# A change to a kernel

A Trainium2 kernel in raw Bass. Each change is traced through the code before it is run; then its result is given, and at the end why.

## The inputs

From the reference program:

~~~python
D_MODEL = 1024
BATCH = 1
SEQ = 256
DEPTH = 2
HEAD_DIM = 64
ROPE_DIM = HEAD_DIM // 4
ROPE_THETA = 500000.0
Q_BLOCK = 128
FOX_HEADS = D_MODEL // (2 * HEAD_DIM)
NSA_HEADS = D_MODEL // (2 * HEAD_DIM)
NSA_KV_GROUPS = 2
NSA_HPG = NSA_HEADS // NSA_KV_GROUPS
CMP_BLOCK = 32
CMP_STRIDE = 16
CMP_HIDDEN = 2 * HEAD_DIM
SLC_BLOCK = 64
SLC_TOPK = 16
WINDOW = 512
DIFF_HEADS = D_MODEL // (2 * HEAD_DIM)
MEM_TOKENS = 256
MEM_HEADS = 4
D_FF = 256 * math.ceil(8 * D_MODEL / 3 / 256)
N_EVEN = (DEPTH + 1) // 2
N_ODD = DEPTH // 2
RMS_EPS = 1e-6
FOX_W = FOX_HEADS * HEAD_DIM
NSA_W = NSA_HEADS * HEAD_DIM
NSA_KV_W = NSA_KV_GROUPS * HEAD_DIM
EVEN_SPLITS = (FOX_W, FOX_W, FOX_W, FOX_HEADS, NSA_W) + (NSA_KV_W,) * 6 + (3 * NSA_HEADS,)
EVEN_IN = sum(EVEN_SPLITS)
MIX_W = FOX_W + NSA_W
DIFF_QK_W = DIFF_HEADS * 2 * HEAD_DIM
DIFF_V_W = DIFF_HEADS * 2 * HEAD_DIM
ODD_IN = 2 * DIFF_QK_W + DIFF_V_W
MEM_W = MEM_HEADS * HEAD_DIM
GRID_W = 64
EPS = 1e-6
NA_HEADS = 8
def setup_inputs(seed=0):
    out = dict(first_inputs(seed))
    for name, value in second_inputs(seed + 1).items():
        if name != "x":
            out[name + "_2"] = value
    return out
def setup_inputs(seed=0):
    import zlib
    import numpy as np
    out = dict(_drawn_inputs(seed))
    spreads = {}
    factors = {'ev_cmp_pos_k': 8.0,
     'ev_cmp_pos_v': 3.152,
     'od_subln_g': 4.622,
     'ffn1_norm_2': 4.678,
     'na_q_norm_2': 8.0,
     'na_k_norm_2': 8.0,
     'na_rpb_2': 26.411,
     'gla_gf_bias_2': 55.808,
     'gla_gb_bias_2': 57.512,
     'gla_out_norm_2': 7.679,
     'mla_cq_norm_2': 8.0,
     'mla_ckv_norm_2': 6.295,
     'mla_q_norm_2': 8.0,
     'mla_k_norm_2': 8.0,
     'ffn2_norm_2': 4.799,
     'gla_gf_up_2': 8.0,
     'gla_gb_up_2': 8.0}
    for name, (base, spread) in spreads.items():
        noise = np.random.default_rng([zlib.crc32(name.encode()), seed]).standard_normal(out[name].shape)
        drawn = base * np.exp(spread * noise) if base else spread * noise
        out[name] = __import__('jax').numpy.asarray(drawn.astype(out[name].dtype))
    for name, factor in factors.items():
        out[name] = (out[name] * factor).astype(out[name].dtype)
    return out
~~~

## The kernel

This version passes the check below. Parts that the changes do not touch are left out, as marked.

~~~python
import math
from collections import namedtuple
from contextlib import ExitStack
import numpy as np
import concourse.bass as bass
from concourse import mybir
F32 = mybir.dt.float32
F32R = mybir.dt.float32r
I32 = mybir.dt.int32
ALU = mybir.AluOpType
ACT = mybir.ActivationFunctionType
AX = mybir.AxisListType
P = 128
T = 256
TT = T // P
D = 1024
KD = D // P
HD = 64
EPS = 1e-6
NEG = -1e30
ROPE_HALF = HD // 8
ROPE_THETA = 500000.0
FOX_H = 8
NSA_H = 8
# ... lines 25 to 28 left out
DIFF_H = 8
LAM_INIT = 0.8 - 0.6 * math.exp(-0.3 * 1)
DEPTH = 2
EV, at = {}, 0
for _name, _w in (("fq", 512), ("fk", 512), ("fv", 512), ("fl", 8), ("nq", 512), ("kc", 128), ("vc", 128),
                  ("ks", 128), ("vs", 128), ("kw", 128), ("vw", 128), ("gl", 24)):
# ... lines 35 to 40 stand in the diff
RPB_R, RPB_C = 2 * NA_WIN_R - 1, 2 * NA_WIN_C - 1
GLA_H, GLA_DK, GLA_DV, GLA_CHUNK, GLA_RANK, GLA_TAU = 4, 64, 128, 64, 16, 16.0
MLA_H, MLA_NOPE, MLA_ROPE, MLA_V = 4, 128, 64, 128
# ... lines 44 to 54 left out
RAW_SLOTS = 6
# ... lines 56 to 60 left out
MLA_FILLS = (2, 0, 2, 0)
# ... lines 62 to 83 left out
    half = MLA_ROPE // 2
# ... lines 85 to 93 left out
    for group in (parts, early):
        cols, c = [], 0
# ... lines 96 to 100 left out
        arrays.append(np.concatenate(cols, axis=1))
# ... lines 102 to 134 left out
class Signal:
    def __init__(self, sem):
        self.sem, self.n = sem, 0
    def up(self, k=1):
        self.n += k
        return self.sem, k
    def now(self):
        return self.sem, self.n
Marks = namedtuple("Marks", "pe act dve pool")
class Bank:
# ... lines 145 to 150 stand in the diff
        self.used = self.landed = None
def gemm_units(W, lo, hi):
    units = []
    nk = W.shape[0] // P
# ... lines 155 to 159 left out
        for k0 in range(0, nk, kk):
# ... lines 161 to 163 left out
def ffn_units(wg, wu, wd):
    units = []
# ... lines 166 to 175 left out
            units.append(Unit((FF_CHUNK // P, D), lambda v, src=src: [(v, src)]))
    return units
def weight_stream(a):
# ... lines 179 to 185 stand in the diff
                units.append(Unit((CMP_BLOCK // 2, P), lambda v, w1=w1: [(v, w1)], split=False))
                units.append(Unit((1, 2 * HD), lambda v, w2=w2: [(v[:, :, 0:HD], w2), (v[:, :, HD:2 * HD], w2)],
                                  split=False))
# ... lines 189 to 208 left out
def program(nc, a, const_where, col_of, out):
    ctx = ExitStack()
    with ctx:
        place = {"next": -(-nc.sbuf_base // 32) * 32}
        def sb(name, shape, dt=F32, over=None):
# ... lines 214 to 225 left out
        h_hi = sb("h_hi", [P, KD, T], F32R)
        h_lo = sb("h_lo", [P, KD, T], F32R)
        hT2 = sb("hT2", [P, KD, T])
        o_buf = sb("o_buf", [P, TT, D])
        early = sb("early", [P, a["early"].shape[1]], over=("o_buf", 0))
        sq = sb("sq", [P, TT, D])
# ... lines 232 to 237 left out
        gate = sb("gate", [P, TT, D])
        qT = sb("qT", [P, KD, T])
        kT = sb("kT", [P, KD, T])
        h2_hi = sb("h2_hi", [P, KD, T], F32R, over=("qT", 0))
        h2_lo = sb("h2_lo", [P, KD, T], F32R, over=("kT", 0))
        tmp = sb("tmp", [P, TT, D])
# ... lines 244 to 246 left out
        gain = sb("gain", [P, TT, D])
# ... lines 248 to 251 left out
        cols = sb("cols", [P, 2, P])
        stat = sb("stat", [P, 64])
        rs = sb("rs", [P, 32])
# ... lines 255 to 257 left out
        up = sb("up", [GLA_RANK + 1, 2, T])
# ... lines 259 to 261 left out
        pe_did = signal("pe_did")
        act_did = signal("act_did")
        dve_did = signal("dve_did")
        pool_did = signal("pool_did")
# ... lines 266 to 270 left out
        out_landed = signal("out_landed")
        misc_landed = signal("misc_landed")
# ... lines 273 to 279 stand in the diff
            v = (early if name in ("upto", "shift") else const)[0:rows_, c:c + w]
            return v if shape is None else v.rearrange("p (a b) -> p a b", a=shape[0])
        ident = C("ident")
        def marks():
            return Marks(pe_did.now(), act_did.now(), dve_did.now(), pool_did.now())
# ... lines 285 to 296 left out
        def load(i):
            u = units[i]
            n = u.shape[0] * u.shape[1]
            slot = i % RAW_SLOTS
# ... lines 301 to 303 left out
            def _(sp):
                if i >= RAW_SLOTS:
                    sp.wait_ge(*units[i - RAW_SLOTS].used)
                for dst, src in u.parts(u.raw):
                    sp.dma_start(dst, src).then_inc(*slot_landed[slot].up(16))
            u.landed = slot_landed[slot].now()
        def part(i):
# ... lines 311 to 316 left out
            def _(act):
                act.wait_ge(*u.landed)
                if i >= HI_SLOTS:
                    act.wait_ge(*split_units[i - HI_SLOTS].used)
                act.copy(hi, raw_).then_inc(*act_did.up())
            @block.vector
            def _(dve):
                dve.wait_ge(*act_did.now())
                dve.tensor_tensor(lo_, raw_, hi.bitcast(F32), ALU.subtract).then_inc(*dve_did.up())
            u.parted = dve_did.now()
        def load_ahead():
# ... lines 328 to 334 stand in the diff
                load(turn["loaded"])
                turn["loaded"] += 1
# ... lines 337 to 347 stand in the diff
                bank = next_bank()
                @block.tensor
                def _(pe):
                    pe.wait_ge(*bank.drained)
                    if ready is not None:
                        pe.wait_ge(*ready(b0))
# ... lines 354 to 362 left out
                full = pe_did.now()
                ps = bank.t[0:width, 0:n * T].rearrange("p (a b) -> p a b", a=n)
                turn["evac"] += 1
                if turn["evac"] % 2 and dst_lo is None:
                    @block.vector
                    def _(dve):
                        dve.wait_ge(*full)
# ... lines 370 to 375 left out
                        else:
                            for b in range(n):
# ... lines 378 to 383 stand in the diff
                    act.wait_ge(*full)
                    if b0 < 2 * group:
# ... lines 386 to 390 left out
                    else:
                        for b in range(n):
                            act.activation(dst(b0 + b, 1), ps[:, b:b + 1, :], ACT.Copy,
# ... lines 394 to 399 stand in the diff
                    dve.wait_ge(*act_did.now())
                    if scale is None:
                        dve.tensor_tensor(dst_lo(b0, n), ps, dst(b0, n).bitcast(F32),
                                          ALU.subtract).then_inc(*dve_did.up())
                    else:
                        for b in range(n):
                            dve.scalar_tensor_tensor(dst_lo(b0 + b, 1), ps[:, b:b + 1, :], scale(b0 + b),
# ... lines 407 to 418 stand in the diff
                    bank.held = True
                k0 = 0
# ... lines 421 to 431 stand in the diff
                        pe.wait_ge(*u.parted)
                        for tt in range(TT):
# ... lines 434 to 440 left out
                    if k0 == nk:
                        for tt in range(TT):
# ... lines 443 to 450 stand in the diff
            def evac(tt, c, n, bank, full):
                if tt == 0:
                    @block.vector
                    def _(dve):
                        dve.wait_ge(*full)
                        dve.wait_ge(*before.pe)
# ... lines 457 to 462 stand in the diff
                            dve.tensor_scalar(dst(tt, c, n), bank.t[:, 0:n], r(tt), None,
                                              ALU.mult).then_inc(*dve_did.up())
                    bank.drained = dve_did.now()
                else:
                    @block.scalar
                    def _(act):
                        act.wait_ge(*full)
                        act.wait_ge(*before.pe)
# ... lines 471 to 476 stand in the diff
                            act.activation(dst(tt, c, n), bank.t[:, 0:n], ACT.Copy,
                                           scale=r(tt)).then_inc(*act_did.up())
                    bank.drained = act_did.now()
            return evac
        def power(dst, n, scale):
            @block.vector
            def _(dve):
                dve.wait_ge(*act_did.now())
                dve.wait_ge(*dve_did.now())
                dve.tensor_scalar(dst, dst, scale, EPS, ALU.mult, ALU.add).then_inc(*dve_did.up())
            @block.gpsimd
# ... lines 488 to 504 stand in the diff
            for src, dst, heads, w, squares in each:
                v = squares[:, :, 0:heads * w].rearrange("p t (h w) -> p t h w", h=heads)
                @block.scalar
                def _(act):
# ... lines 509 to 512 left out
                    for tt in range(TT):
                        act.activation(v[:, tt], src[:, tt], ACT.Square).then_inc(*act_did.up())
                squared.append((v, act_did.now()))
            for (src, dst, heads, w, squares), (v, done) in zip(each, squared):
                @block.vector
                def _(dve):
# ... lines 519 to 522 left out
                    for tt in range(TT):
                        dve.tensor_reduce(dst[:, tt * heads:(tt + 1) * heads], v[:, tt], AX.X,
                                          ALU.add).then_inc(*dve_did.up())
                power(dst, TT * heads, 1.0 / w)
        def scale_heads(dst, src, r, heads):
# ... lines 528 to 534 left out
            def _(dve):
                dve.wait_ge(*before.pe)
                dve.wait_ge(*before.act)
                dve.wait_ge(*before.dve)
                dve.wait_ge(*before.pool)
                part(dve, 0).then_inc(*dve_did.up())
            @block.gpsimd
            def _(pool):
                pool.wait_ge(*before.pe)
                pool.wait_ge(*before.act)
                pool.wait_ge(*before.dve)
                pool.wait_ge(*before.pool)
                part(pool, 1).then_inc(*pool_did.up())
        attended = {}
        def attention(jobs):
# ... lines 550 to 581 left out
                        dve.scalar_tensor_tensor(smask[:, i % ATT_SLOTS, 0:n], bank.t[:, 0:n], j["scale"], j["bias"],
                                                 ALU.mult, ALU.add).then_inc(*dve_did.up())
# ... lines 584 to 594 left out
                        dve.tensor_scalar(js[:, 0:1], js[:, 1:2], j["scale"], None, ALU.mult).then_inc(*dve_did.up())
# ... lines 596 to 630 left out
                def _(act):
                    act.wait_ge(*s["turned"])
                    if i >= ATT_SLOTS:
                        act.wait_ge(*st[i - ATT_SLOTS]["summed"])
                    act.copy(pT[0:kb, i % ATT_SLOTS, 0:nb, :],
                             bank.t[0:kb, 0:nb * P].rearrange("p (a b) -> p a b", a=nb)).then_inc(*act_did.up())
# ... lines 637 to 649 left out
            def summed(i):
# ... lines 651 to 663 left out
                def _(dve):
# ... lines 665 to 668 left out
                    if j.get("add"):
                        dve.scalar_tensor_tensor(j["out"], bank.t[:, 0:j["dv"]], js[:, 3:4], j["out"],
                                                 ALU.mult, ALU.add).then_inc(*dve_did.up())
                    else:
                        dve.tensor_scalar(j["out"], bank.t[:, 0:j["dv"]], js[:, 3:4], None,
                                          ALU.mult).then_inc(*dve_did.up())
# ... lines 675 to 685 left out
        def ffn(ready, r, finish):
# ... lines 687 to 690 left out
            pair = [banks[0:2], banks[2:4]]
            acc = banks[4:8]
# ... lines 693 to 706 stand in the diff
                        for k in range(u.shape[0]):
                            m = three_products(pe, pair[c % 2][tt].t[:, :], h_hi[:, k0 + k, ts_], h_lo[:, k0 + k, ts_],
# ... lines 709 to 711 left out
            def hidden(c):
                full = pe_did.now()
                for tt in range(TT):
                    bank = pair[c % 2][tt]
                    @block.scalar
                    def _(act):
                        act.wait_ge(*full)
                        if c >= 2:
# ... lines 720 to 731 stand in the diff
                                                 ff_silu[:, c % 2, tt, :], ALU.mult, ALU.mult).then_inc(*dve_did.up())
                    hid_done[(c, tt)] = bank.drained = dve_did.now()
# ... lines 734 to 746 left out
                def _(act):
                    act.wait_ge(*turned[c])
                    if c >= 2:
                        act.wait_ge(*down_done[c - 2])
                    act.copy(ff_hi[:, c % 2, :, :], ps).then_inc(*act_did.up())
                @block.vector
                def _(dve):
                    dve.wait_ge(*act_did.now())
                    dve.tensor_tensor(ff_lo[:, c % 2, :, :], ps, ff_hi[:, c % 2, :, :].bitcast(F32),
                                      ALU.subtract).then_inc(*dve_did.up())
# ... lines 757 to 787 left out
        x_ready = [const_landed.now()] * 2
        def add_half(tt, half, bank, full):
            @block.vector
            def _(dve):
                dve.wait_ge(*full)
                dve.wait_ge(*act_did.now())
                xs = x[:, tt, half * 512:(half + 1) * 512]
                dve.scalar_tensor_tensor(xs, bank.t[:, :], 0.5, xs, ALU.mult, ALU.add).then_inc(*dve_did.up())
            x_ready[half] = bank.drained = dve_did.now()
        def hi_of(buf):
# ... lines 798 to 809 stand in the diff
            turn["gain"] += 1
            @block.sync
            def _(sp):
                sp.wait_ge(*gain_used[g])
# ... lines 814 to 855 stand in the diff
        @block.scalar
        def _(act):
            act.dma_start(const[:, :], a["const"]).then_inc(*const_landed.up(16))
            act.dma_start(rows[:, :, :], a["rows"]).then_inc(*const_landed.up(16))
        @block.sync
        def _(sp):
            sp.dma_start(x[:, :, :], a["x"][0].rearrange("(t p) d -> p t d", p=P)).then_inc(*const_landed.up(16))
        landed = const_landed.now()
        @block.scalar
        def _(act):
# ... lines 866 to 870 left out
            act.dma_start(gate[:, :, :], a["mem"][0].rearrange("(t p) d -> p t d", p=P)).then_inc(*late_landed.up(16))
# ... lines 872 to 875 left out
        def _(pool):
            for l in range(DEPTH):
                flat = a["na_rpb_2"][l].rearrange("h r c -> h (r c)")[:, TBL_LO:TBL_HI]
                pool.dma_start(table[l], flat.unsqueeze(1).broadcast_to([NA_H, GRID_W, TBL_W])).then_inc(
                    *table_landed.up(16))
        @block.vector
        def _(dve):
            dve.wait_ge(*landed)
        @block.scalar
        def _(act):
            act.wait_ge(*landed)
        @block.gpsimd
        def _(pool):
            pool.wait_ge(*landed)
            pool.memset(rs[:, :], 1.0).then_inc(*pool_did.up())
        bank = next_bank()
        @block.tensor
        def _(pe):
            pe.wait_ge(*landed)
            for tile in range(2):
                m = pe.transpose(bank.t[:, tile * P:(tile + 1) * P], rows[:, tile, :], ident)
            m.then_inc(*pe_did.up())
        full = pe_did.now()
# ... lines 899 to 907 left out
        bank.drained = dve_did.now()
        def rotate(v, heads, half, cos, sin, work=sq):
# ... lines 910 to 951 left out
        def heads_of(c, n, w=HD, buf=z):
            return buf[:, :, c:c + n * w].rearrange("p t (h w) -> p t h w", h=n)
# ... lines 954 to 978 left out
        cos1, sin1 = rope[:, 0], rope[:, 1]
# ... lines 980 to 986 left out
        def rope_tables():
            stage("rope tables")
            @block.vector
            def _(dve):
                def then(i):
# ... lines 992 to 1010 left out
            def _(act):
# ... lines 1012 to 1014 left out
                act.wait_ge(*pool_did.now())
                act.activation(sin1, ang, ACT.Sin).then_inc(*act_did.up())
# ... lines 1017 to 1019 left out
            def _(dve):
# ... lines 1021 to 1023 left out
                dve.wait_ge(*pool_did.now())
                dve.tensor_tensor(cos1, sin_h, sin_h, ALU.mult).then_inc(*dve_did.up())
                dve.wait_ge(*dve_did.now())
                dve.tensor_scalar(cos1, cos1, -2.0, 1.0, ALU.mult, ALU.add).then_inc(*dve_did.up())
# ... lines 1028 to 1034 stand in the diff
            lfs = small[:, 80:96].rearrange("p (t h) -> p t h", t=TT)
            c_neg = hT2[0:FOX_H, 7, :]
            there = {}
            def log_f():
                @block.vector
                def _(dve):
# ... lines 1041 to 1043 left out
                    dve.tensor_tensor(lf, z[:, :, EV["fl"]:EV["fl"] + FOX_H],
                                      vec[:, 0:FOX_H].unsqueeze(1).broadcast_to([P, TT, FOX_H]),
                                      ALU.add).then_inc(*dve_did.up())
# ... lines 1047 to 1049 left out
            def sum_log_f():
                bank = next_bank()
                @block.tensor
                def _(pe):
                    pe.wait_ge(*bank.drained)
                    pe.wait_ge(*there["lf"].dve)
# ... lines 1056 to 1060 left out
                def _(dve):
                    dve.wait_ge(*pe_did.now())
                    dve.tensor_scalar(c_neg, bank.t[0:FOX_H, 0:T], -(HD ** 0.5), None, ALU.mult).then_inc(*dve_did.up())
                bank.drained = dve_did.now()
            to_z = to_sbuf(lambda tt, c, n: z[:, tt, c:c + n], rs_of(0))
            def evac(tt, c, n, bank, full):
                to_z(tt, c, n, bank, full)
# ... lines 1068 to 1113 stand in the diff
            wins = [hT2[:, 2 * m:2 * m + 2, :] for m in range(2)]
            def compress():
                before = marks()
# ... lines 1117 to 1133 left out
                        def _(dve):
                            dve.wait_ge(*pe_did.now())
                            dve.tensor_copy(wins[m][:, g, :], bank.t[:, 0:T]).then_inc(*dve_did.up())
# ... lines 1137 to 1139 left out
                second, inner, inner_banks = [], [], []
# ... lines 1141 to 1161 left out
                    def _(dve):
                        dve.wait_ge(*before.pool)
                        dve.wait_ge(*pe_did.now())
                        dve.tensor_copy(pos_h, bank2.t[:, 0:1]).then_inc(*dve_did.up())
# ... lines 1166 to 1174 left out
                    def _(act):
                        act.wait_ge(*positioned)
                        act.activation(hidden, bank.t[:, 0:2 * NC], ACT.Gelu_apprx_tanh,
                                       bias=sq[:, 0, 64 + m:65 + m]).then_inc(*act_did.up())
# ... lines 1179 to 1210 left out
            jobs = []
# ... lines 1212 to 1221 left out
            for h in range(NSA_H):
                b, g = HD * (h % 2), h // (NSA_H // 2)
                for tt in range(TT):
# ... lines 1225 to 1232 left out
                    for m, name in enumerate(("vs", "vw")):
                        jobs.append(dict(qk=[(q, kT[b:b + HD, 4 + 2 * m + g, 0:n])], n=n, bias=causal[:, tt, 0:n],
                                         scale=HD ** -0.5, dv=HD,
# ... lines 1236 to 1246 stand in the diff
            rotate(heads_of(0, 32), 32, ROPE_HALF, cos1, sin1)
            to_T(KD, lambda b, tt: z[:, tt, b * P:(b + 1) * P], lambda b, n: qT[:, b:b + n, :])
            to_T(KD, lambda b, tt: z[:, tt, D + b * P:D + (b + 1) * P], lambda b, n: kT[:, b:b + n, :])
            jobs = []
            for h in range(DIFF_H):
                for tt in range(TT):
                    n = (tt + 1) * P
                    for m in range(2):
                        b = HD * m
                        jobs.append(dict(qk=[(qT[b:b + HD, h, tt * P:(tt + 1) * P], kT[b:b + HD, h, 0:n])], n=n,
                                         bias=causal[:, tt, 0:n], scale=HD ** -0.5, dv=2 * HD,
# ... lines 1258 to 1280 stand in the diff
            gemm(h2_in, KD, W, to_sbuf(lambda tt, c, n: z[:, tt, 2 * W + c:2 * W + c + n], rs_of(28)), ready)
            ready = pre_norm(x, col_of[("pre", l, 2)], rs[:, 0:2])
# ... lines 1283 to 1285 left out
            jobs = []
            for h in range(MEM_H):
                b = HD * (h % 2)
                for tt in range(TT):
                    jobs.append(dict(qk=[(qT[b:b + HD, h // 2, tt * P:(tt + 1) * P], kT[b:b + HD, h // 2, :])], n=T,
                                     bias=None, scale=HD ** -0.5, dv=HD,
                                     v=[z[:, kb, 2 * W + h * HD:2 * W + (h + 1) * HD] for kb in range(TT)],
# ... lines 1293 to 1311 stand in the diff
        bias_there = {}
        work2 = hT2[:, :, :].rearrange("p (t a) n -> p t (a n)", t=TT)
# ... lines 1314 to 1330 left out
            def _(pool):
                pool.wait_ge(*got)
                for tt in range(TT):
                    pool.tensor_tensor(bias_h[s][:, tt, :], bias_h[s][:, tt, :], C("na"), ALU.add).then_inc(
                        *pool_did.up())
# ... lines 1336 to 1338 left out
            def _(act):
                act.wait_ge(*pe_did.now())
                act.wait_ge(*act_did.now())
                act.wait_ge(*dve_did.now())
                act.wait_ge(*pool_did.now())
                act.activation(dst, src, ACT.Silu).then_inc(*act_did.up())
# ... lines 1345 to 1356 left out
            turn["filler"] = gemm_steps(h_in, KD, D, gates, before)
        def branch(i, y, scale=None, after=None, fills=0):
# ... lines 1359 to 1378 left out
                    def _(pool):
                        pool.wait_ge(*dve_did.now())
                        mixed = o_buf[:, tt, c:c + n]
                        pool.tensor_tensor(mixed, mixed, tmp[:, tt, c:c + n], ALU.add).then_inc(*pool_did.up())
# ... lines 1383 to 1417 left out
        def gated_linear(l):
            stage('gla')
            NP2 = GLA_H // 2
            NCH = T // GLA_CHUNK
# ... lines 1422 to 1435 left out
            def _(pool):
                pool.wait_ge(*before.pe)
                pool.wait_ge(*before.act)
                pool.wait_ge(*before.dve)
                pool.wait_ge(*before.pool)
                pool.memset(lowT, 1.0).then_inc(*pool_did.up())
# ... lines 1442 to 1521 left out
            def _(act):
                act.wait_ge(*pe_did.now())
                act.wait_ge(*before.dve)
                act.activation(dec, bank.t[:, 0:16], ACT.Exp).then_inc(*act_did.up())
# ... lines 1526 to 1681 left out
            def _(dve):
                dve.wait_ge(*pe_did.now())
                dve.wait_ge(*act_did.now())
                dve.wait_ge(*dve_did.now())
                dve.wait_ge(*pool_did.now())
                dve.tensor_tensor(og, og, gr, ALU.mult).then_inc(*dve_did.up())
# ... lines 1688 to 1764 left out
            def _(dve):
                dve.wait_ge(*full)
                dve.wait_ge(*act_did.now())
                xs = x[:, tt, c:c + n]
                dve.tensor_tensor(xs, xs, bank.t[:, 0:n], ALU.add).then_inc(*dve_did.up())
# ... lines 1770 to 1809 left out
~~~

## The check

Each version is built for the chip and then run in the instruction-level simulator with its race detector on. The run must end, and the outputs must be finite and agree with the reference within bounds. A version can fail by a data race, a semaphore race, a deadlock, NaN or inf, wrong values, a read of memory that it has not written, or a refusal by the build. The simulator fills memory that was never written with NaN and refuses most reads of bytes that still belong to an earlier tile. The race detector takes semaphore waits and drains, with what follows from them, as order. Queue order serves between TensorE's matmuls and transposes, except in the row-tile case below; on another engine it does not order a compute instruction's write after an earlier compute instruction's read, whatever the distance. It also counts as data races, when nothing orders them, two engines on one PSUM bank and 32-partition quadrant, reads included; two matmuls from different row tiles of one tiling mode into one bank and quadrant; and two Pool instructions in which different Q7 cores both read or both write the same 16 partitions, the cores being counted from each operand's start partition. A wait on an engine's compute instruction covers its earlier compute instructions. Most reads of SBUF or PSUM bytes last written under another tensor's name are refused, padding included.

## Change 1, to the kernel above

~~~diff
--- before.py
+++ after.py
@@ -35,6 +35,7 @@
     EV[_name] = at
     at += _w
 EV_IN = at
+EV_STARTS = (2560, 1536, 2048, 0, 512, 1024)
 GRID_W = 64
 NA_H = 8
 NA_WIN_R, NA_WIN_C = 8, 16
@@ -145,6 +146,15 @@
     def __init__(self, tensor, start):
         self.t, self.drained = tensor, start
         self.held = False
+class Ready:
+    def __init__(self, groups, n, rest=None):
+        self.groups, self.n, self.rest = groups, n, rest
+    def upto(self, k):
+        return self.groups[min((k - 1) // self.n, len(self.groups) - 1)]
+    def have(self, k):
+        if self.rest is not None and k > len(self.groups) * self.n:
+            rest, self.rest = self.rest, None
+            self.groups += rest()
 class Unit:
     def __init__(self, shape, parts, split=True):
         self.shape, self.parts, self.split = shape, parts, split
@@ -179,7 +189,8 @@
     units = []
     for l in range(DEPTH):
         if l % 2 == 0:
-            units += gemm_units(a["ev_w_in"][0], 0, EV_IN)
+            for c in EV_STARTS:
+                units += gemm_units(a["ev_w_in"][0], c, min(c + 512, EV_IN))
             for m in "kv":
                 w1 = a[f"ev_cmp_w1_{m}"][0].rearrange("(k p) n -> p k n", p=P)
                 w2 = a[f"ev_cmp_w2_{m}"][0].unsqueeze(1)
@@ -273,7 +284,8 @@
         units = weight_stream(a)
         split_units = [u for u in units if u.split]
         banks = [Bank(ctx.enter_context(nc.psum_tensor(f"bank{i}", [P, 512], F32)), dve_did.now()) for i in range(8)]
-        turn = {"bank": 0, "evac": 0, "gain": 0, "taken": 0, "loaded": 0, "parted": 0, "filler": None}
+        turn = {"bank": 0, "evac": 0, "gain": 0, "taken": 0, "loaded": 0, "parted": 0, "filler": None,
+                "normed": pool_did.now()}
         block = ctx.enter_context(nc.Block())
         def C(name, shape=None, rows_=P):
             c, w = const_where[name]
@@ -328,7 +340,7 @@
             while turn["loaded"] < RAW_SLOTS:
                 load(turn["loaded"])
                 turn["loaded"] += 1
-        def take():
+        def prepare():
             def free(of, n, slots):
                 return n < len(of) and (n < slots or of[n - slots].used is not None)
             while free(units, turn["loaded"], RAW_SLOTS):
@@ -337,11 +349,14 @@
             while free(split_units, turn["parted"], HI_SLOTS) and split_units[turn["parted"]].landed is not None:
                 part(turn["parted"])
                 turn["parted"] += 1
+        def take():
+            prepare()
             i = turn["taken"]
             turn["taken"] += 1
             return units[i]
         def to_T(nblk, src, dst, width=P, scale=None, group=2, dst_lo=None, ready=None, fills=0, after=None):
             before = marks() if after is None else after
+            groups = []
             fill(fills)
             for b0 in range(0, nblk, group):
                 n = min(group, nblk - b0)
@@ -378,6 +393,7 @@
                                 dve.tensor_scalar(dst(b0 + b, 1), ps[:, b:b + 1, :], scale(b0 + b), None,
                                                   ALU.mult).then_inc(*dve_did.up())
                     bank.drained = dve_did.now()
+                    groups.append(marks())
                     continue
                 @block.scalar
                 def _(act):
@@ -394,6 +410,7 @@
                                            scale=scale(b0 + b)).then_inc(*act_did.up())
                 bank.drained = act_did.now()
                 if dst_lo is None:
+                    groups.append(marks())
                     continue
                 @block.vector
                 def _(dve):
@@ -407,12 +424,17 @@
                                                      dst(b0 + b, 1).bitcast(F32), ALU.mult,
                                                      ALU.subtract).then_inc(*dve_did.up())
                 bank.drained = dve_did.now()
+                groups.append(marks())
+            return Ready(groups, group)
         def three_products(pe, out, x_hi, x_lo, u, k, cols_, start, stop):
             pe.matmul(out, x_hi, u.hi[:, k, cols_], start=start, stop=False)
             pe.matmul(out, x_hi, u.lo[:, k, cols_], start=False, stop=False)
             return pe.matmul(out, x_lo, u.hi[:, k, cols_], start=False, stop=stop)
-        def gemm_steps(h, nk, width, evac, ready):
-            for c in range(0, width, 512):
+        def gemm_steps(h, nk, width, evac, ready, starts=None):
+            if isinstance(ready, Marks):
+                ready = Ready([ready], nk)
+            starts = starts or range(0, width, 512)
+            for c in starts:
                 n = min(512, width - c)
                 pair = [next_bank() for _ in range(TT)]
                 for bank in pair:
@@ -421,11 +443,13 @@
                 while k0 < nk:
                     u = take()
                     assert u.shape[1] == n
+                    ready.have(k0 + u.shape[0])
+                    there = ready.upto(k0 + u.shape[0])
                     @block.tensor
                     def _(pe):
-                        if c == 0 and k0 == 0:
-                            pe.wait_ge(*ready.act)
-                            pe.wait_ge(*ready.dve)
+                        if c == starts[0]:
+                            pe.wait_ge(*there.act)
+                            pe.wait_ge(*there.dve)
                         if k0 == 0:
                             for bank in pair:
                                 pe.wait_ge(*bank.drained)
@@ -443,8 +467,8 @@
                             pair[tt].held = False
                             evac(tt, c, n, pair[tt], pe_did.now())
                     yield True
-        def gemm(h, nk, width, evac, ready=None):
-            for _ in gemm_steps(h, nk, width, evac, ready or marks()):
+        def gemm(h, nk, width, evac, ready=None, starts=None):
+            for _ in gemm_steps(h, nk, width, evac, ready or marks(), starts):
                 pass
         def to_sbuf(dst, r=None, bias_before=None):
             before = marks()
@@ -457,6 +481,7 @@
                         dve.wait_ge(*before.act)
                         dve.wait_ge(*before.dve)
                         dve.wait_ge(*before.pool)
+                        dve.wait_ge(*turn["normed"])
                         if r is None:
                             dve.tensor_copy(dst(tt, c, n), bank.t[:, 0:n]).then_inc(*dve_did.up())
                         else:
@@ -471,6 +496,7 @@
                         act.wait_ge(*before.act)
                         act.wait_ge(*before.dve)
                         act.wait_ge(*before.pool)
+                        act.wait_ge(*turn["normed"])
                         if r is None:
                             act.copy(dst(tt, c, n), bank.t[:, 0:n]).then_inc(*act_did.up())
                         else:
@@ -488,17 +514,21 @@
             def _(pool):
                 pool.wait_ge(*dve_did.now())
                 pool.tensor_tensor(dst, dst, C("minus_half")[:, 0:n], ALU.pow).then_inc(*pool_did.up())
-        def rstd_rows(src, dst):
+        def rstd_rows(src, dst, start=None, src_ready=None):
+            start = start or marks()
+            src_ready = src_ready or start.dve
             @block.scalar
             def _(act):
-                act.wait_ge(*pe_did.now())
-                act.wait_ge(*act_did.now())
-                act.wait_ge(*dve_did.now())
-                act.wait_ge(*pool_did.now())
+                act.wait_ge(*start.pe)
+                act.wait_ge(*start.act)
+                act.wait_ge(*start.dve)
+                act.wait_ge(*start.pool)
+                act.wait_ge(*src_ready)
                 for tt in range(TT):
                     act.activation(sq[:, tt, :], src[:, tt, :], ACT.Square,
                                    accum_out=dst[:, tt:tt + 1]).then_inc(*act_did.up())
             power(dst, TT, 1.0 / D)
+            turn["normed"] = pool_did.now()
         def rstd_heads(*each):
             before = marks()
             squared = []
@@ -693,14 +723,18 @@
             turn["bank"] = 0
             hid_done, turned, split, down_done = {}, {}, {}, {}
             def gate_up(c, u, k0):
+                if c == 0 and k0 > 0:
+                    turn["bank"] = 2
+                ready.have(k0 + u.shape[0])
+                there = ready.upto(k0 + u.shape[0])
                 @block.tensor
                 def _(pe):
                     if k0 == 0:
                         for bank in pair[c % 2]:
                             pe.wait_ge(*bank.drained)
-                        if c == 0:
-                            pe.wait_ge(*ready.act)
-                            pe.wait_ge(*ready.dve)
+                    if c == 0:
+                        pe.wait_ge(*there.act)
+                        pe.wait_ge(*there.dve)
                     pe.wait_ge(*u.parted)
                     for tt in range(TT):
                         ts_ = slice(tt * P, (tt + 1) * P)
@@ -720,12 +754,13 @@
                             act.wait_ge(*hid_done[(c - 2, tt)])
                         elif tt == 0:
                             act.wait_ge(*before.dve)
-                            act.wait_ge(*before.pool)
+                            act.wait_ge(*turn["normed"])
                         act.activation(ff_silu[:, c % 2, tt, :], bank.t[:, 0:FF_CHUNK], ACT.Silu,
                                        scale=r(tt)).then_inc(*act_did.up())
                     @block.vector
                     def _(dve):
                         dve.wait_ge(*act_did.now())
+                        dve.wait_ge(*turn["normed"])
                         if c >= 2:
                             dve.wait_ge(*turned[c - 2])
                         dve.scalar_tensor_tensor(ff_hid[:, c % 2, tt, :], bank.t[:, FF_CHUNK:2 * FF_CHUNK], r(tt),
@@ -798,12 +833,18 @@
             return lambda b, n: buf[:, b:b + n, :]
         def pre_norm(src, col, r):
             stage('pre norm')
-            to_T(KD, lambda b, tt: src[:, tt, b * P:(b + 1) * P], hi_of(h_hi), dst_lo=hi_of(h_lo),
-                 scale=lambda b: cols[:, col // P, col % P + b:col % P + b + 1],
-                 ready=lambda b: x_ready[b // (KD // 2)])
-            ready = marks()
-            rstd_rows(src, r)
-            return ready
+            start = marks()
+            HALF = KD // 2
+            def half(k0):
+                return to_T(HALF, lambda b, tt: src[:, tt, (k0 + b) * P:(k0 + b + 1) * P],
+                            lambda b, n: h_hi[:, k0 + b:k0 + b + n, :], dst_lo=lambda b, n: h_lo[:, k0 + b:k0 + b + n, :],
+                            scale=lambda b: cols[:, col // P, col % P + k0 + b:col % P + k0 + b + 1],
+                            ready=lambda b: x_ready[k0 // HALF], after=start)
+            def rest():
+                second = half(HALF).groups
+                rstd_rows(src, r, start, x_ready[1])
+                return second
+            return Ready(half(0).groups, 2, rest)
         gain_used = [const_landed.now()] * 2
         def load_gain(src):
             g = turn["gain"] % 2
@@ -814,42 +855,49 @@
                 sp.dma_start(gain[:, g, :], src.partition_broadcast(P)).then_inc(*gain_landed[g].up(16))
             return gain[:, g, :], gain_landed[g].now(), g
         class Sublayer:
-            def __init__(self):
-                self.y, self.before = {}, marks()
-            def squares(self, tt, c, n, bank, full):
+            def __init__(self, g):
+                self.before, self.gain = marks(), g
+            def leave(self, tt, c, n, bank, full):
                 half = c // 512
+                gv, landed, _ = self.gain
                 @block.scalar
                 def _(act):
                     act.wait_ge(*full)
                     act.wait_ge(*self.before.dve)
                     act.wait_ge(*self.before.pool)
-                    act.activation(sq[:, tt, c:c + n], bank.t[:, 0:n], ACT.Square,
+                    act.activation(sq[:, tt, c:c + n], bank.t[:, 0:n], ACT.Square, scale=D ** -0.5,
                                    accum_out=stat[:, 56 + half * 2 + tt:57 + half * 2 + tt]).then_inc(*act_did.up())
-                self.y[(tt, half)] = bank
-            def finish(self, g):
-                gv, landed, slot = g
+                self.squared = act_did.now()
+                @block.vector
+                def _(dve):
+                    dve.wait_ge(*full)
+                    dve.wait_ge(*landed)
+                    dve.tensor_tensor(o_buf[:, tt, c:c + n], bank.t[:, 0:n], gv[:, c:c + n],
+                                      ALU.mult).then_inc(*dve_did.up())
+                    dve.wait_ge(*self.squared)
+                bank.drained = dve_did.now()
+            def finish(self):
                 stage('post norm')
                 r = stat[:, 60:62]
                 @block.vector
                 def _(dve):
-                    dve.wait_ge(*act_did.now())
-                    dve.tensor_tensor(r, stat[:, 56:58], stat[:, 58:60], ALU.add).then_inc(*dve_did.up())
-                power(r, TT, 1.0 / D)
+                    dve.wait_ge(*self.squared)
+                    dve.scalar_tensor_tensor(r, stat[:, 56:58], EPS, stat[:, 58:60], ALU.add,
+                                             ALU.add).then_inc(*dve_did.up())
+                @block.gpsimd
+                def _(pool):
+                    pool.wait_ge(*dve_did.now())
+                    pool.tensor_tensor(r, r, C("minus_half")[:, 0:TT], ALU.pow).then_inc(*pool_did.up())
                 @block.vector
                 def _(dve):
-                    dve.wait_ge(*landed)
                     dve.wait_ge(*pool_did.now())
                     for half in range(2):
                         cs = slice(half * 512, (half + 1) * 512)
                         for tt in range(TT):
-                            dve.scalar_tensor_tensor(o_buf[:, tt, cs], self.y[(tt, half)].t[:, :], r[:, tt:tt + 1],
-                                                     gv[:, cs], ALU.mult, ALU.mult).then_inc(*dve_did.up())
-                        dve.wait_ge(*dve_did.now())
-                        dve.tensor_tensor(x[:, :, cs], x[:, :, cs], o_buf[:, :, cs], ALU.add).then_inc(*dve_did.up())
+                            dve.scalar_tensor_tensor(x[:, tt, cs], o_buf[:, tt, cs], r[:, tt:tt + 1], x[:, tt, cs],
+                                                     ALU.mult, ALU.add).then_inc(*dve_did.up())
                         x_ready[half] = dve_did.now()
-                gain_used[slot] = dve_did.now()
-                for bank in self.y.values():
-                    bank.drained = dve_did.now()
+                gain_used[self.gain[2]] = dve_did.now()
         def rs_of(c):
             return lambda tt: rs[:, c + tt:c + tt + 1]
         h_in, h2_in = (h_hi, h_lo), (h2_hi, h2_lo)
@@ -1028,7 +1076,15 @@
                 dve.tensor_tensor(small[:, 24:25], small[:, 23:24], small[:, 22:23], ALU.subtract).then_inc(*dve_did.up())
                 dve.wait_ge(*dve_did.now())
                 dve.tensor_scalar(neg_lam, small[:, 24:25], -LAM_INIT, None, ALU.add).then_inc(*dve_did.up())
-        def even_mixer():
+        def halves_of_o(scale=None, marks_of=None):
+            HALF = KD // 2
+            marks_of = marks_of or [marks()] * 2
+            def half(k0):
+                return to_T(HALF, lambda b, tt: o_buf[:, tt, (k0 + b) * P:(k0 + b + 1) * P],
+                            lambda b, n: h_hi[:, k0 + b:k0 + b + n, :], dst_lo=lambda b, n: h_lo[:, k0 + b:k0 + b + n, :],
+                            scale=scale, after=marks_of[k0 // HALF]).groups
+            return Ready(half(0), 2, lambda: half(HALF))
+        def even_mixer(post_gain):
             stage('even proj')
             ready = pre_norm(x, col_of[("pre", 0, 0)], rs[:, 0:2])
             lf = small[:, 32:48].rearrange("p (t h) -> p t h", t=TT)
@@ -1068,46 +1124,49 @@
                 if tt < TT - 1:
                     return
                 there[c] = marks()
-                if c == 0:
+                if c == 2560:
                     rope_tables()
-                elif c == 1024:
-                    to_T(4, lambda b, tt: z[:, tt, EV["fq"] + b * P:EV["fq"] + (b + 1) * P],
-                         lambda b, n: qT[:, b:b + n, :], after=there[512])
                 elif c == 1536:
                     log_f()
                 elif c == 2048:
                     sum_log_f()
-                    rotate(heads_of(EV["nq"], 10), 10, ROPE_HALF, cos1, sin1)
-                    rotate(heads_of(EV["ks"], 2), 2, ROPE_HALF, cos1, sin1)
-                    there["nq"] = marks()
-            gemm(h_in, KD, EV_IN, evac, ready)
-            rotate(heads_of(EV["kw"], 2), 2, ROPE_HALF, cos1, sin1)
+                    sparse_keys()
+                elif c == 0:
+                    to_T(4, lambda b, tt: z[:, tt, EV["nq"] + b * P:EV["nq"] + (b + 1) * P],
+                         lambda b, n: qT[:, 4 + b:4 + b + n, :], after=there["nq"])
+                    to_T(4, lambda b, tt: tmp[:, tt, b * P:(b + 1) * P], lambda b, n: kT[:, 4 + b:4 + b + n, :],
+                         after=there["sparse"])
+                elif c == 512:
+                    to_T(4, lambda b, tt: z[:, tt, EV["fq"] + b * P:EV["fq"] + (b + 1) * P],
+                         lambda b, n: qT[:, b:b + n, :], after=there[0])
             sgate = stat[:, 0:TT * 3 * NSA_H].rearrange("p (t h) -> p t h", t=TT)
-            before = marks()
-            @block.scalar
-            def _(act):
-                act.wait_ge(*before.pe)
-                act.wait_ge(*before.act)
-                act.wait_ge(*before.dve)
-                act.activation(sgate, z[:, :, EV["gl"]:EV["gl"] + 3 * NSA_H], ACT.Sigmoid).then_inc(*act_did.up())
             kd = tmp[:, :, 0:512].rearrange("p t (b c d) -> p t b c d", b=4, c=2)
-            @block.gpsimd
-            def _(pool):
-                pool.wait_ge(*before.pe)
-                pool.wait_ge(*before.act)
-                pool.wait_ge(*before.dve)
-                pool.wait_ge(*before.pool)
-                for m, name in enumerate(("ks", "kw")):
-                    for c in range(2):
-                        for tt in range(TT):
-                            pool.tensor_copy(kd[:, tt, 2 * m:2 * m + 2, c, :],
-                                             heads_of(EV[name], 2)[:, tt]).then_inc(*pool_did.up())
-            copied = marks()
+            def sparse_keys():
+                rotate(heads_of(EV["nq"], 10), 10, ROPE_HALF, cos1, sin1)
+                there["nq"] = marks()
+                rotate(heads_of(EV["ks"], 2), 2, ROPE_HALF, cos1, sin1)
+                rotate(heads_of(EV["kw"], 2), 2, ROPE_HALF, cos1, sin1)
+                before = marks()
+                @block.scalar
+                def _(act):
+                    act.wait_ge(*before.pe)
+                    act.wait_ge(*before.act)
+                    act.wait_ge(*before.dve)
+                    act.activation(sgate, z[:, :, EV["gl"]:EV["gl"] + 3 * NSA_H], ACT.Sigmoid).then_inc(*act_did.up())
+                @block.gpsimd
+                def _(pool):
+                    pool.wait_ge(*before.act)
+                    pool.wait_ge(*before.dve)
+                    pool.wait_ge(*before.pool)
+                    for m, name in enumerate(("ks", "kw")):
+                        for c in range(2):
+                            for tt in range(TT):
+                                pool.tensor_copy(kd[:, tt, 2 * m:2 * m + 2, c, :],
+                                                 heads_of(EV[name], 2)[:, tt]).then_inc(*pool_did.up())
+                there["sparse"] = marks()
+            gemm(h_in, KD, EV_IN, evac, ready, EV_STARTS)
             to_T(4, lambda b, tt: z[:, tt, EV["fk"] + b * P:EV["fk"] + (b + 1) * P], lambda b, n: kT[:, b:b + n, :],
-                 after=there[1024])
-            to_T(4, lambda b, tt: z[:, tt, EV["nq"] + b * P:EV["nq"] + (b + 1) * P],
-                 lambda b, n: qT[:, 4 + b:4 + b + n, :], after=there["nq"])
-            to_T(4, lambda b, tt: tmp[:, tt, b * P:(b + 1) * P], lambda b, n: kT[:, 4 + b:4 + b + n, :], after=copied)
+                 after=there[512])
             kcT = hT2[:, 4:6, :].rearrange("p a b -> p (a b)")[:, 0:2 * NC]
             vcmp = hT2[:, 6, 0:2 * HD]
             NL = CMP_BLOCK // 2
@@ -1236,11 +1295,12 @@
                                          v=[z[:, kb, EV[name] + g * HD:EV[name] + (g + 1) * HD] for kb in range(tt + 1)],
                                          out=dst, add=True, mul=sgate[:, tt, 3 * h + 1 + m:3 * h + 2 + m]))
             attention(jobs)
-            to_T(KD, lambda b, tt: o_buf[:, tt, b * P:(b + 1) * P], hi_of(h_hi), dst_lo=hi_of(h_lo))
-            out_ = Sublayer()
-            gemm(h_in, KD, D, out_.squares)
+            prepare()
+            ready = halves_of_o()
+            out_ = Sublayer(post_gain)
+            gemm(h_in, KD, D, out_.leave, ready)
             return out_
-        def diff_mixer():
+        def diff_mixer(post_gain):
             stage('diff proj')
             ready = pre_norm(x, col_of[("pre", 1, 0)], rs[:, 0:2])
             gemm(h_in, KD, 3 * D, to_sbuf(lambda tt, c, n: z[:, tt, c:c + n], rs_of(0)), ready)
@@ -1258,23 +1318,31 @@
                                          v=[z[:, kb, 2 * D + h * P:2 * D + (h + 1) * P] for kb in range(tt + 1)],
                                          out=o_buf[:, tt, h * P:(h + 1) * P], add=(m == 1),
                                          mul=neg_lam if m == 1 else None))
+            ov = o_buf[:, :, :].rearrange("p t (h w) -> p t h w", h=DIFF_H)
+            HH = DIFF_H // 2
+            def norm(half):
+                o = ov[:, :, half * HH:(half + 1) * HH, :]
+                r = rs[:, 2 + half * TT * HH:2 + (half + 1) * TT * HH]
+                rstd_heads((o, r, HH, P, sq[:, :, half * 512:(half + 1) * 512]))
+                scale_heads(o, o, r, HH)
+                normed.append(marks())
+            normed = []
+            jobs[2 * TT * HH + 1]["then"] = lambda: norm(0)
             attention(jobs)
-            ov = o_buf[:, :, :].rearrange("p t (h w) -> p t h w", h=DIFF_H)
-            rstd_heads((ov, rs[:, 2:2 + TT * DIFF_H], DIFF_H, P, sq))
-            scale_heads(ov, ov, rs[:, 2:2 + TT * DIFF_H], DIFF_H)
+            prepare()
+            norm(1)
             c = col_of["subln"] % P
-            to_T(KD, lambda b, tt: o_buf[:, tt, b * P:(b + 1) * P], hi_of(h_hi), dst_lo=hi_of(h_lo),
-                 scale=lambda b: cols[:, 1, c:c + 1])
-            out_ = Sublayer()
-            gemm(h_in, KD, D, out_.squares)
+            ready = halves_of_o(scale=lambda b: cols[:, 1, c:c + 1], marks_of=normed)
+            out_ = Sublayer(post_gain)
+            gemm(h_in, KD, D, out_.leave, ready)
             return out_
-        def memory_attention(l, post_norm):
+        def memory_attention(l, post_gain, post_norm):
             stage('mem proj')
             W = MEM_H * HD
             c = col_of[("mem", l)]
-            to_T(KD, lambda b, tt: gate[:, tt, b * P:(b + 1) * P], hi_of(h2_hi), dst_lo=hi_of(h2_lo),
+            ready = to_T(KD, lambda b, tt: gate[:, tt, b * P:(b + 1) * P], hi_of(h2_hi), dst_lo=hi_of(h2_lo),
                  scale=lambda b: cols[:, 0, c + b:c + b + 1], after=attended["o"])
-            ready = marks()
+            prepare()
             post_norm()
             stage('mem proj')
             gemm(h2_in, KD, W, to_sbuf(lambda tt, c, n: z[:, tt, W + c:W + c + n], rs_of(28)), ready)
@@ -1293,19 +1361,18 @@
                                      out=o_buf[:, tt, h * HD:(h + 1) * HD]))
             attention(jobs)
             to_T(2, lambda b, tt: o_buf[:, tt, b * P:(b + 1) * P], hi_of(h_hi), dst_lo=hi_of(h_lo))
-            out_ = Sublayer()
-            gemm(h_in, W // P, D, out_.squares)
+            out_ = Sublayer(post_gain)
+            gemm(h_in, W // P, D, out_.leave)
             return out_
         for l in range(DEPTH):
-            gains = [load_gain(a["sandwich_g"][l, 1, :])]
-            mixed = (even_mixer if l % 2 == 0 else diff_mixer)()
-            gains.append(load_gain(a["sandwich_g"][l, 3, :]))
-            memory_attention(l, lambda: mixed.finish(gains[0])).finish(gains[1])
-            g = load_gain(a["sandwich_g"][l, 5, :])
+            mixed = (even_mixer if l % 2 == 0 else diff_mixer)(load_gain(a["sandwich_g"][l, 1, :]))
+            remembered = memory_attention(l, load_gain(a["sandwich_g"][l, 3, :]), mixed.finish)
+            prepare()
+            remembered.finish()
             ready = pre_norm(x, col_of[("pre", l, 4)], rs[:, 0:2])
-            out_ = Sublayer()
-            ffn(ready, rs_of(0), lambda tt, half, bank, full: out_.squares(tt, half * 512, 512, bank, full))
-            out_.finish(g)
+            out_ = Sublayer(load_gain(a["sandwich_g"][l, 5, :]))
+            ffn(ready, rs_of(0), lambda tt, half, bank, full: out_.leave(tt, half * 512, 512, bank, full))
+            out_.finish()
         bias_h = [gain[:, i // 2, (i % 2) * 512:(i % 2 + 1) * 512].rearrange("p (t k) -> p t k", t=TT)
                   for i in range(4)]
         bias_free = [dve_did.now() for _ in range(4)]
~~~

### Trace

1. Hunks in order.
 - EV_STARTS: new order of the even projection's column chunks. `Ready`: lists of marks per block group, with a lazy `rest`.
 - `weight_stream`: units follow EV_STARTS.
 - `turn["normed"]`: a pool_did mark. `take` is split into `prepare` and `take`. `to_T` returns a Ready.
 - `gemm_steps`: waits per unit, plus `starts`. `to_sbuf`: waits on `normed`.
 - `rstd_rows`: takes start marks; writes sq and rs.
 - `ffn.gate_up`: waits per unit and sets the bank cursor to 2.
 - `pre_norm`: two halves of four blocks.
 - `Sublayer.leave`/`finish`: read PSUM banks; touch sq, stat 56:62, o_buf, gain, x.
 - `even_mixer`: reordered steps. `halves_of_o` and the diff mixer: halved o_buf transposes; the memory function: `post_gain`, `ready` from `to_T`, and a `prepare` call. Driver loop: new argument order and `prepare` calls.

2. EV_STARTS. The widths are 512 x 3, 8, 512, 128 x 6 and 24, so EV_IN = 2848. The starts 2560, 1536, 2048, 0, 512, 1024 cover 0 to 2848, and the 2560 chunk is 288 wide. `units += gemm_units(a["ev_w_in"][0], c, min(c + 512, EV_IN))` gives n = 288 there, and `n = min(512, width - c)` with width = EV_IN gives 288 as well, so `assert u.shape[1] == n` holds.

3. Do the even steps read columns before they are evacuated? The offsets are fl 1536, nq 1544, kc 2056, vc 2184, ks 2312, vs 2440, kw 2568, vw 2696, gl 2824. `log_f` runs after chunk 1536. `sparse_keys` runs after 2048, and needs 1544 to 2184, 2312 to 2440, 2568 to 2696 and 2824 to 2848, all of which lie in chunks 2560, 1536 and 2048. The fq transpose runs at c == 512 with `after=there[0]`, and fk with `after=there[512]`. `there["nq"]` and `there["sparse"]` exist before c == 0. `sgate` and `kd` are bound before `gemm(...)` is called, so the closures resolve.

4. Ready by hand. `pre_norm` makes four blocks in groups of 2, so two groups at first. A unit that reaches k = 4 gives index min(3 // 2, 1) = 1. At k = 5 to 8, `k > len(self.groups) * self.n` (5 > 4) calls `rest`, giving four groups, and k = 8 has index 3. `rest` is cleared before its call, so it runs once. For plain marks, `Ready([ready], nk)` always gives index 0. PE waits act and dve for each unit of the first chunk; later chunks follow on the same PE queue.

5. Is `normed` stale in the first evacuation? `evac` is emitted when `k0 == nk`, after `have(8)` has run `rest` and so `rstd_rows`, whose last line is `turn["normed"] = pool_did.now()`. The DVE branch reads `turn["normed"]` at that emission, so rs is complete for it. In ffn, `hidden(0)` appears to follow its `gate_up` calls; that call site is left out.

6. `rstd_rows` after `start`: ACT writes sq after `start.pe/act/dve/pool` and reads src after `x_ready[1]`. The transposes of the second half only read x, so two readers coexist. `power` then waits `act_did.now()` before it uses dst. This closes on those waits.

7. `Sublayer.leave`, first trip (even mixer, tt = 0, c = 0), on bank B with the matmul mark `full`. ACT stream: `act.wait_ge(*full)`, `before.dve`, `before.pool`, then `act.activation(sq[:, tt, c:c + n], bank.t[:, 0:n], ACT.Square, ...)`, which reads PSUM bank B on 128 partitions. DVE stream: `dve.wait_ge(*full)`, `dve.wait_ge(*landed)`, then `dve.tensor_tensor(o_buf[:, tt, c:c + n], bank.t[:, 0:n], gv[:, c:c + n], ALU.mult)`, which reads the same bank B on the same four quadrants. Only after that instruction comes `dve.wait_ge(*self.squared)`.

8. Does anything else order the two reads? `full` is a PE increment that both wait on; it puts both after the matmul and neither after the other. `landed` is a gain DMA's semaphore, with no ACT link to this Square. ACT's `before.dve` was taken when the Sublayer was made, before the gemm, so it covers no tensor_tensor of `leave`. The trailing wait puts only later DVE instructions after the Square. The two reads of bank B stay unordered.

9. Could two reads be harmless? The Trainium skill's PSUM page says that ScalarE and VectorE reading one bank and quadrant together raise the collision error, reads against reads included, and the check counts the pair likewise.

10. Middle trip, tt = 1: the trailing wait of tt = 0 holds DVE until Square 0 is done, but tt = 1 has its own bank and its own Square, and its tensor_tensor still waits only for `full` and `landed`. The last trip, in ffn through `out_.leave(tt, half * 512, 512, bank, full)`, has the same shape. Every call carries the pair.

11. Bank release: `bank.drained = dve_did.now()` holds the tensor_tensor's count, which is incremented before DVE waits for `squared`. A PE write that waits `drained` alone is therefore not ordered after ACT's Square by that mark. Other waits may cover the Square before the bank is reused, for instance `finish`, which waits `self.squared`. This is a second possible conflict, not needed for the verdict.

12. o_buf in `leave`: the DVE write follows `full`, and the PE queue issued the o_buf transposes before these matmuls, so a wait on the later PE mark covers them. That closes the write after read. In the ffn, PE's products follow transposes that waited x_ready, whose marks follow `remembered.finish` and its o_buf reads.

13. `finish`: `scalar_tensor_tensor(r, stat[:, 56:58], EPS, stat[:, 58:60], ALU.add, ALU.add)` gives mean plus eps, because scale = D ** -0.5 makes each square x²/D. Pool raises it to the minus half after DVE; DVE waits pool before it reads r, and that chain also covers the o_buf writes. All operands are in SBUF and [P, 1] scalars are legal.

14. Gain slots: layer 0 uses 0, 1, 0 and layer 1 uses 1, 0, 1. Each reload waits `gain_used[g]`, set by the preceding `finish` on that slot, which is emitted earlier. No cycle appears in the printed lines; the callers' order in `attention` is left out.

15. Weighing. The projection order, the Ready indices and the norm marks hold in what is printed. The ACT Square and the DVE multiply in `leave` read the same PSUM bank with no order between them, from the first output projection on, on any schedule, since the detector judges order by semaphores. The early bank release ranks behind it. The forecast is a data race on a PSUM bank.

Verdict before the run: it fails with a data race (chance of passing: 3 in 100).

### Result

The version failed with a data race.

~~~text
PsumBankConflict: PSUM bank conflict (core 0): DVE READ(bank7) and the earlier Activation READ(bank7) both use PSUM bank 7, partitions 0-31, and nothing orders them: the earlier instruction is Activation instruction #186 and engine DVE is only synchronized with Activation instructions through #185.
Prior Instruction I-4594 : ACT Activation wait:S[pool_did]>=29 out=[dt.float32@sq_56_set:[[2048, 128], [1, 512]], dt.float32@stat_77_set+56:[[64, 128], [1, 1]]] in=[dt.float32@bank7_set:[[512, 128], [1, 512]], 0, 0.03125, 0] func=ActivationFunctionType.Square  update:S[act_did]++1
Current Instruction I-4599 : DVE TensorTensor wait:S[gain_landed0]>=16 out=[dt.float32@o_buf_54_set:[[2048, 128], [1, 512]]] in=[dt.float32@bank7_set:[[512, 128], [1, 512]], dt.float32@gain_71_set:[[2048, 128], [1, 512]]] op=AluOpType.mult  update:S[dve_did]++1
~~~

## Trying a fix

Steps 7 and 8 found it: I-4594, ACT instruction #186, is the Square; I-4599 is the DVE multiply, waiting on gain_landed0. Both read bank7, and DVE is synchronized only through ACT #185. The trailing `dve.wait_ge(*self.squared)` must precede the multiply, which also mends the release in step 11.

~~~diff
--- before.py
+++ after.py
@@ -873,7 +873,7 @@
                     dve.wait_ge(*full)
                     dve.wait_ge(*landed)
+                    dve.wait_ge(*self.squared)
                     dve.tensor_tensor(o_buf[:, tt, c:c + n], bank.t[:, 0:n], gv[:, c:c + n],
                                       ALU.mult).then_inc(*dve_did.up())
-                    dve.wait_ge(*self.squared)
                 bank.drained = dve_did.now()
             def finish(self):
~~~

The multiply now follows the Square on its bank, and `bank.drained` then implies both reads. No count or allocation changes. The Square waits only for marks made before it, so the moved wait should close no cycle. The remaining risk is a second fault hidden behind this early stop, likely in the diff mixer's `then` hook or the feed-forward part, whose surroundings are left out; the printed orders otherwise hold, so passing is more likely than not. Chance of passing: 77 in 100.

The patched version passed the check.

The pass confirms that the moved wait removes the conflict and that no second fault hid behind it in the simulator; the patched version was not run on a chip. The patch cures the fault. It gives up only the overlap of the two reads of one bank, which the rule forbids anyway, and it keeps the rest of the change. The early release named in step 11 is closed by the same move, but no run tested that point alone.

## Why change 1 failed

The deciding rule is in the message and in the check's text, and the Trainium skill's PSUM page agrees: ScalarE and VectorE reads of one bank and quadrant collide, with status 1004 and mostly wrong data when they overlap. A chip could be harmed too, where the two reads overlap in time (this kernel: not run).

Before the change, ACT alone read these banks during the gemm. DVE read them in `finish`, behind `dve.wait_ge(*act_did.now())` and the chain through `power`.

The trace in hindsight. Steps 7 and 8 decided it, and both hold. Step 7's even-mixer trip likely fits the reported pair.

Step 11's early `bank.drained` mark was a second doubt that the message does not test; in the patched version the multiply waits for the Square before `drained` is set. Step 5 on `hidden(0)` and step 14 on the order in `attention` rest partly on left-out lines; the patched version's pass shows no fault there under the check.

To carry over. When a change lets two of TensorE, ScalarE and VectorE use the same PSUM bank and 32-partition quadrant, reads included, check that one use waits, directly or through other waits, for the other's completion before it starts. For two readers, a shared wait on the matmul, or a wait placed after the second read, does not order them.
